# A change to a kernel

A Trainium2 kernel in raw Bass. Each change is traced through the code before it is run; then its result is given, and at the end why.

## The inputs

From the reference program:

~~~python
D_MODEL = 1024
BATCH = 1
SEQ = 256
DEPTH = 1
EPS = 1e-6
CONV_WIDTH = 4
N_BRANCHES = 3
GMLP_WIDTH = D_MODEL
GMLP_GROUPS = 8
GMLP_GROUP_DIM = GMLP_WIDTH // GMLP_GROUPS
GMLP_CHUNK = 128
LRU_WIDTH = D_MODEL
LRU_HEADS = 8
LRU_HEAD_DIM = LRU_WIDTH // LRU_HEADS
LRU_C = 8.0
SSD_WIDTH = D_MODEL
SSD_HEAD_DIM = 64
SSD_HEADS = SSD_WIDTH // SSD_HEAD_DIM
SSD_GROUPS = 4
SSD_HEADS_PER_GROUP = SSD_HEADS // SSD_GROUPS
SSD_STATE = 128
SSD_CHUNK = 128
SSD_CONV_DIM = SSD_WIDTH + 2 * SSD_GROUPS * SSD_STATE
MLP_HIDDEN = 4 * D_MODEL
GMLP_IN = 2 * GMLP_WIDTH
LRU_IN = 2 * LRU_WIDTH
SSD_IN = SSD_WIDTH + SSD_CONV_DIM + SSD_HEADS
GATE_IN = N_BRANCHES * D_MODEL
D_IN = GMLP_IN + LRU_IN + SSD_IN + GATE_IN
SPLIT_POINTS = (GMLP_IN,
                GMLP_IN + LRU_IN,
                GMLP_IN + LRU_IN + SSD_WIDTH,
                GMLP_IN + LRU_IN + SSD_WIDTH + SSD_CONV_DIM,
                GMLP_IN + LRU_IN + SSD_IN)
HEAD_DIM = 64
ATT_HEADS = 8
D_FF = 2816
def setup_inputs(seed=0):
    out = dict(first_inputs(seed))
    for name, value in second_inputs(seed + 1).items():
        if name != "x":
            out[name + "_2"] = value
    return out
def setup_inputs(seed=0):
    import zlib
    import numpy as np
    out = dict(_drawn_inputs(seed))
    spreads = {}
    factors = {'lru_b_r': 8.0,
     'lru_b_i': 6.653,
     'rwkv_w2_2': 2.798,
     'rwkv_k_k_2': 2.768,
     'rwkv_lnx_w_2': 3.679,
     'rwkv_lnx_b_2': 22.2,
     'ffn2_post_g_2': 3.543,
     'attn_out_g_2': 2.824,
     'rwkv_r_k_2': 2.892}
    for name, (base, spread) in spreads.items():
        noise = np.random.default_rng([zlib.crc32(name.encode()), seed]).standard_normal(out[name].shape)
        drawn = base * np.exp(spread * noise) if base else spread * noise
        out[name] = __import__('jax').numpy.asarray(drawn.astype(out[name].dtype))
    for name, factor in factors.items():
        out[name] = (out[name] * factor).astype(out[name].dtype)
    return out
~~~

## The kernel

This version passes the check below. Parts that the changes do not touch are left out, as marked.

~~~python
from contextlib import ExitStack
import numpy as np
import concourse.bass as bass
from concourse import mybir
F32 = mybir.dt.float32
F32R = mybir.dt.float32r
BF16 = mybir.dt.bfloat16
ALU = mybir.AluOpType
ACT = mybir.ActivationFunctionType
AX_X = mybir.AxisListType.X
P = 128
T = 256
D = 1024
KB = D // P
CH = 128
NCH = T // CH
RING = 4
WRING = 6
# ... lines 19 to 21 left out
SSD_HEADS = 16
# ... lines 23 to 25 left out
HD = 64
# ... lines 27 to 32 left out
RWKV_ORDER = (12, 13, 14, 4, 5, 6, 7, 0, 1, 2, 3, 8, 9, 10, 11)
# ... lines 34 to 63 left out
        self.segs, self.mixed, self.tiles, self.rings, self.before = {}, {}, [], [], []
        self.last, self.turn = {}, 0
# ... lines 66 to 69 left out
        self.last[ring] = len(self.rings)
# ... lines 71 to 78 left out
        self.last, self.turn = {}, 1
# ... lines 80 to 140 left out
OUT_P, MLP_P, FFN1_P, MIX_P, FFN2_P = range(5)
CONST_DMAS = 2
def tiles(n):
    return ((i, i % RING, i // RING) for i in range(n))
def at(eng, i, size=1):
    return bass.ds(i * size, size)
class Steps:
    def __init__(self, eng, sem):
        self.eng, self.sem, self.n = eng, sem, 0
    def do(self, ins):
        ins.then_inc(self.sem, 1)
        self.n += 1
    def settle(self, back=0):
        self.eng.wait_ge(self.sem, self.n - back)
# ... lines 155 to 161 stand in the diff
    "hid_t hid_hi acc_done tok_ev tok_sq tok_sd diag turned op_hi inv_h inv_wide scale_read mean_h x_scaled "
    "x_final "
    "rope_in att_in masks_in padded us_in lora_in lora_mm lora_sig g_ev kk_norm kd_in "
    "l_ex decay_exp bonus_in bonus_mm rope_mm rope_ev "
    "vt_tr vt_ev s_mm s_ev s_red s_exp p_tr p_ev o_mm o_ev o_sq o_sqrt o_fin o_tr "
    "v_tok_mm v_tok_ev kka cb_made cbaq_made y_att_ev prod_mm nt_ev nt_in qb_ev ac_ev qc_ev ct_ev bt_ev "
    "tt_first u_mm u_ev t_ev tt_mm tt_ev bonus_ev y_taken "
    "x_mm x_ev sa_mm sa_ev yy_mm ss_mm ss_ev y_sq y_sqrt y_norm y_fm y_inner out_done"
).split()
def allocate(nc, ctx):
    k = Kit()
    k.nc = nc
    def sb(name, shape, dtype=F32):
        return ctx.enter_context(nc.sbuf_tensor(name, shape, dtype))
# ... lines 176 to 183 left out
    k.tri = sb("tri", [P, P])
# ... lines 185 to 197 left out
    k.arena = sb("arena", [P, arena_floats + 6 * KB * T])
    k.operand = {}
    for n, name in enumerate(("A", "B0", "B1")):
        off = arena_at + 4 * (arena_floats + 2 * n * KB * T)
        k.operand[name] = [
            nc.alloc_sbuf_tensor_at(f"operand_{name}_{part}", [P, KB, T], F32R, offset=off + 4 * h * KB * T)
            for h, part in enumerate(("hi", "lo"))]
    k.slots = [ctx.enter_context(nc.psum_tensor(f"product{i}", [P, 512], F32)) for i in range(RING)]
    k.bank = [ctx.enter_context(nc.psum_tensor(f"bank{i}", [P, 512], F32)) for i in range(4)]
    k.conv_bank = [k.bank[0], k.bank[1], k.bank[3]]
    k.decay_bank = k.bank[0:2] + k.slots[0:2]
# ... lines 209 to 218 left out
    k.before = k.plan.before
# ... lines 220 to 235 left out
        k.act_before[name], n = n, n + blocks
        k.act_after[name] = n
    def region(start, blocks, width=T):
        return k.arena[:, start:start + blocks * width].rearrange("p (b t) -> p b t", b=blocks)
    pad = T + 3
    k.xbc_pad = region(0, 16, pad)
    k.xdt = region(0, NCH, D)
    k.xdec = k.arena[:, 2048:3072]
    k.state = k.arena[:, 3072:4096]
    k.gm_sq = region(0, 8)
    k.xc = region(4144, 16)
    k.z = region(8240, 8)
    k.v = region(10288, 8)
    k.u = region(12336, 8)
# ... lines 250 to 264 stand in the diff
    k.wi = region(1024, 8, P)
    k.gws = region(20528, 8, P)
    k.bs = region(21552, 8, P)
    k.xb = k.z
    k.r = region(4144, 8)
    k.i = region(4144 + 2048, 8)
    k.a = region(0, 8)
    k.t = region(2048, 8)
    k.sq0 = k.v
    k.sq = k.g
    k.f_tok = k.arena[:, 8240:10288].rearrange("p (m n) -> p m n", m=2)
    k.x_tok = k.arena[:, 12336:14384].rearrange("p (m n) -> p m n", m=2)
    k.hid = k.v
    k.sg = k.t
# ... lines 279 to 291 left out
    k.reset = k.arena[:, 10784:11808]
# ... lines 293 to 299 left out
    k.cbaq = k.arena[:, tail + 4096:tail + 12288].rearrange("p (w d b t) -> p w d b t", w=4, d=2, b=AB)
    k.att_v = region(tail, NCH, 512)
    k.att_s = region(tail + 1024, 2, 512)
    k.att_p = region(tail + 2048, 2, 512)
    k.att_o = region(tail + 3072, NCH, 512)
    k.att_mask = region(22048, 2)
    units = lambda start: region(start, 8, RC)
    k.vtok = k.arena[:, 4096:5120].rearrange("p (c b v) -> p c b v", b=AB, c=NRC)
    k.masks = k.arena[:, 5120:6144]
# ... lines 309 to 313 left out
    k.xs, k.sa, k.st = units(0), units(512), units(2048)
    k.ysq = k.arena[:, 2560:3072].rearrange("p (c b v) -> p c b v", b=AB, c=2)
    k.ytok = k.pre[:].rearrange("p c (b v) -> p c b v", b=AB)
    k.lora = k.arena[:, tail + 10240:tail + 11776].rearrange("p (w n) -> p w n", w=3)
# ... lines 318 to 321 left out
class Small:
    def __init__(self, k):
# ... lines 324 to 335 left out
        self.adt = s[:, 384:416]
        self.acs = s[:, 416:448]
# ... lines 338 to 350 left out
def sync_program(k, sp, a, out):
# ... lines 352 to 359 left out
    for part in range(4):
        b2 = slice(2 * part, 2 * part + 2)
        sp.wait_ge(k.s["out_done"], part + 1)
        sp.dma_start(out[:, b2, :], k.x[:, b2, :]).then_inc(k.s["x_in"], 16)
    sp.wait_ge(k.s["x_in"], 96)
def gpsimd_program(k, pool):
    def low_parts(first, last):
        for t in range(first, last):
            slot, w = t % WRING, k.widths[t]
            pool.wait_ge(k.s["hi_ready"], t + 1)
            for part in (slice(0, w // 2), slice(w // 2, w)):
                last = k.nc.gpsimd.tensor_tensor(k.wlo[:, slot, part], k.raw[:, slot, part],
                                                 k.whi[:, slot, part].bitcast(F32), ALU.subtract)
# ... lines 373 to 383 left out
def block_product(k, ps, slot, op, b, blocks):
    n = slice(b * P, (b + 1) * P)
    mm, w_hi, w_lo = k.nc.tensor.matmul, k.whi[:, slot, n], k.wlo[:, slot, n]
    mm(ps, w_hi, op.hi[:, b, :], start=b == 0, stop=False)
    mm(ps, w_hi, op.lo[:, b, :], start=False, stop=False)
    return mm(ps, w_lo, op.hi[:, b, :], start=False, stop=b == blocks - 1)
# ... lines 390 to 406 left out
        last = block_product(k, k.product[n][:, 0:T], t % WRING, op, b, kt)
    last.then_inc(k.s["tiles_used"], 1)
def dense(k, pe, name, after=None, between=None):
# ... lines 410 to 423 left out
def token_product(k, pe, t, op, j, n, order, ready=None):
    mm, slot, b = k.nc.tensor.matmul, t % WRING, j % KB
# ... lines 426 to 430 left out
    for m, half in order:
        tok = slice(m * P, (m + 1) * P)
        hi, lo = op.hi[:, b, tok], op.lo[:, b, tok]
        ps, cols = k.bank[2 * m + half][:], slice(512 * half, 512 * half + 512)
        mm(ps, hi, k.whi[:, slot, cols], start=j == 0, stop=False)
        mm(ps, lo, k.whi[:, slot, cols], start=False, stop=False)
        last = mm(ps, hi, k.wlo[:, slot, cols], start=False, stop=j == n - 1)
# ... lines 438 to 460 left out
def column_sums(k, src, blocks, bank, weights=None):
    for b in range(blocks):
        last = k.nc.tensor.matmul(bank, (weights or k.ones)[:], src[:, b, :], start=b == 0, stop=b == blocks - 1)
    return last
def tensor_program(k, pe):
    s, mm, c = k.s, k.nc.tensor.matmul, Small(k)
    pe.wait_ge(s["consts_in"], 16 * CONST_DMAS)
    norms = [0]
    def rms_sum(norm, b, src):
        pe.wait_ge(s["sq"], KB * norm + b + 1)
        last = mm(k.bank[0][:, 0:T], k.ones[:], src[:, b, :], start=b == 0, stop=b == KB - 1)
# ... lines 472 to 480 left out
        dense(k, pe, name, after=after)
    def sums_between():
        norm = norms[0]
        norms[0] += 1
        def one(b):
            pe.wait_ge(s["sq"], KB * norm + b + 1)
            last = mm(k.slots[0][:, 0:T], k.ones[:], k.sq[:, b, :], start=b == 0, stop=b == KB - 1)
# ... lines 488 to 500 left out
    for b in range(KB):
        mm(ps, k.wdt_hi[:, b, :], op.hi[:, b, :], start=b == 0, stop=False)
        mm(ps, k.wdt_hi[:, b, :], op.lo[:, b, :], start=False, stop=False)
        last = mm(ps, k.wdt_lo[:, b, :], op.hi[:, b, :], start=False, stop=b == KB - 1)
    last.then_inc(s["dt_mm"], 1)
    def dt_by_token(i):
        if i == 1:
            pe.wait_ge(s["dt_scaled"], 1)
            for ch in range(NCH):
# ... lines 510 to 513 left out
    def x_by_token(n):
        ch, half = n // 2, n % 2
        if n >= 2:
            pe.wait_ge(s["xs_ev"], n - 1)
        for b in range(4):
            last = k.nc.tensor.transpose(k.bank[2 + n % 2][:, b * P:(b + 1) * P],
                                         k.xc[:, half * 4 + b, ch * P:(ch + 1) * P], k.ident[:])
        last.then_inc(s["xs_tr"], 1)
    def cb(ch):
        if ch == 0:
            pe.wait_ge(s["xs_ev"], 4)
        else:
            pe.wait_ge(s["b_ev"], 1)
        for g in range(GROUPS):
            tok = slice(ch * P, (ch + 1) * P)
            last = mm(k.bank[3 - ch][:, g * P:(g + 1) * P], k.xc[:, 8 + g, tok], k.xc[:, 12 + g, tok],
                      start=True, stop=True)
        last.then_inc(s["cb_mm"], 1)
    def states(half):
        for g in range(2):
            gg = half * 2 + g
            last = mm(k.bank[(1, 2)[half]][:, g * 256:(g + 1) * 256], k.bt[:, gg * P:(gg + 1) * P],
                      k.xdec[:, gg * 256:(gg + 1) * 256], start=True, stop=True)
        last.then_inc(s["st_mm"], 1)
    def ssd_inputs(i):
        if i == 1:
            pe.wait_ge(s["dt_made"], 2)
            mm(k.bank[1][:, 0:32], k.tri[:], c.adt, start=True, stop=True)
            mm(k.bank[1][:, 32:64], k.ones[:], c.adt, start=True, stop=True).then_inc(s["dt_mm"], 1)
# ... lines 543 to 547 left out
            x_by_token(2)
            x_by_token(3)
        elif i == 5:
            pe.wait_ge(s["xs_ev"], 3)
            for g in range(GROUPS):
                last = k.nc.tensor.transpose(k.bank[2][:, g * P:(g + 1) * P], k.xc[:, 8 + g, 0:P], k.ident[:])
            last.then_inc(s["b_tr"], 1)
        elif i == 6:
            cb(0)
            cb(1)
    dense(k, pe, "u", after=ssd_inputs)
    pe.wait_ge(s["xdec"], 1)
    pe.wait_ge(s["dt_made"], 3)
    states(0)
# ... lines 562 to 591 stand in the diff
        column_sums(k, k.gn_sq[:, 2 * g:2 * g + 2, :], 2, k.bank[g // 2][:, (g % 2) * T:(g % 2 + 1) * T]).then_inc(s["gn_mm"], 1)
    pe.wait_ge(s["act_out"], k.act_after["v"])
    pe.wait_ge(s["y_ev"], 8)
    column_sums(k, k.v, KB, k.bank[2][:, 0:T]).then_inc(s["v_stat_mm"], 1)
    dense(k, pe, "gt")
    pe.wait_ge(s["v_sq"], 2)
    column_sums(k, k.gm_sq, KB, k.bank[3][:, 0:T]).then_inc(s["v_stat_mm"], 1)
    dense(k, pe, "gate_c")
    def v_by_token(n):
        ch, half = n // 2, n % 2
        if n >= 2:
            pe.wait_ge(s["v_ev"], n - 1)
        for b in range(4):
            last = k.nc.tensor.transpose(k.bank[n % 2][:, b * P:(b + 1) * P],
                                         k.v[:, half * 4 + b, ch * P:(ch + 1) * P], k.ident[:])
        last.then_inc(s["v_tr"], 1)
    def mix(n):
        if n >= 2:
            pe.wait_ge(s["op_ready"], k.made["y_a"].base + 2 * n - 2)
        for g in (2 * n, 2 * n + 1):
            for ch in range(NCH):
                last = mm(k.bank[n % 2][:, (g % 2) * T + ch * P:(g % 2) * T + (ch + 1) * P],
# ... lines 614 to 633 left out
    def recurrent_gates(b):
# ... lines 635 to 639 left out
        mm(k.bank[2 + b % 2][:, 0:T], k.wr[:, b, :], k.xb[:, b, :], start=True, stop=True)
        mm(k.bank[2 + b % 2][:, T:512], k.wi[:, b, :], k.xb[:, b, :], start=True, stop=True).then_inc(s["ri_mm"], 1)
# ... lines 642 to 649 left out
    def stream_scale():
        for m in range(2):
            pe.wait_ge(s["inv_h"], 1)
            last = mm(k.slots[0][:, T + m * P:T + (m + 1) * P], c.inv[:, m:m + 1].to_broadcast([P, P]), k.ident[:],
                      start=True, stop=True)
        last.then_inc(s["inv_wide"], 1)
    def mixed(name, order, between=None, scale=False):
# ... lines 657 to 661 left out
        for kind, j in m.order[LEAD:]:
# ... lines 663 to 667 left out
            else:
                if scale and slot == m.slot[first] + LEAD + 2:
                    stream_scale()
                if between and slot == m.slot[first] + LEAD + 3:
                    pe.wait_ge(s["scale_read"] if scale else s["rms_sqrt"], 1 if scale else norms[0])
# ... lines 673 to 678 left out
    mixed("ffn1", BY_TOKENS, sums_between(), scale=True)
# ... lines 680 to 682 left out
    def lora(which, src, banks, half=None):
        rows = slice(0, P) if half is None else slice(64 * half, 64 * half + 64)
        for b in range(AB):
            last = mm(banks[b // 2][:, (b % 2) * T:(b % 2 + 1) * T], k.lora[rows, which, b * P:(b + 1) * P],
                      src[rows, :], start=True, stop=True)
        return last
    def by_head(out, lhs, rhs, start=True, stop=True):
        for rows in (slice(0, HD), slice(HD, P)):
            last = mm(out[rows], lhs[rows], rhs[rows], start=start, stop=stop)
# ... lines 692 to 708 left out
    def turn_pairs(pairs):
        for n in pairs:
            for b in (2 * n, 2 * n + 1):
                last = mm(k.bank[n][:, (b % 2) * T:(b % 2 + 1) * T], k.pre[:, 2, 0:P], k.qkv[:, b, :],
                          start=True, stop=True)
            last.then_inc(s["rope_mm"], 1)
    def behind_qkv(i):
        if i == 0:
            pe.wait_ge(s["lora_sig"], 16)
            pe.wait_ge(s["kk_norm"], 1)
            for ch in range(NCH):
                for b in range(AB):
                    last = mm(k.bank[0][:, 8 * ch + 2 * b:8 * ch + 2 * b + 2], k.kk_sq[:, b, ch * P:(ch + 1) * P],
# ... lines 722 to 726 left out
        if i == 3:
            pe.wait_ge(s["kk_norm"], 6)
            for ch in range(NCH):
# ... lines 730 to 742 left out
        if i == 7:
            pe.wait_ge(s["v_tok_ev"], 2)
            pe.wait_ge(s["bonus_in"], 1)
            for b in range(AB):
                last = mm(k.bank[2 + b // 2][:, (b % 2) * T:(b % 2 + 1) * T], k.blk[:], k.bonus[:, b, :],
# ... lines 748 to 758 left out
    for ch in range(NCH):
# ... lines 760 to 763 left out
    def scores(h):
# ... lines 765 to 767 left out
        for it in range(NCH):
            last = mm(k.score_bank[:, it * T:(it + 1) * T], k.qkv[q:q + 64, h // 2, it * P:(it + 1) * P],
                      k.qkv[q:q + 64, 4 + h // 2, :], start=True, stop=True)
        last.then_inc(s["s_mm"], 1)
    def turned_probabilities(h):
# ... lines 773 to 775 left out
        for jt in range(NCH):
            for it in range(NCH):
# ... lines 778 to 780 left out
    def weighted_values(h):
        pe.wait_ge(s["p_ev"], h + 1)
        for it in range(NCH):
            for jt in range(NCH):
                last = mm(k.prob_bank[:, it * 64:it * 64 + 64],
                          k.att_p[:, h % 2, jt * T + it * P:jt * T + (it + 1) * P],
                          k.att_v[:, jt, h * 64:h * 64 + 64], start=jt == 0, stop=jt == NCH - 1)
# ... lines 788 to 798 left out
    def attention_by_feature():
        pe.wait_ge(s["o_fin"], 1)
        for b in range(AB):
            chunks = k.slots[2 + b // 2][:, (b % 2) * T:(b % 2 + 1) * T].rearrange("p (c t) -> p c t", c=NRC)
            for ch in range(NCH):
# ... lines 804 to 818 left out
    def heads(bank, u, lhs, rhs, start=True, stop=True, shared=False):
        for rows in (slice(0, HD), slice(HD, P)):
            last = mm(bank[rows, u * RC:(u + 1) * RC], lhs[rows], rhs[rows], start=start, stop=stop,
# ... lines 822 to 988 left out
    last = seg.n if last is None else last
# ... lines 990 to 1001 left out
def make_operand(k, v, steps, name, first, src, scalar=None):
# ... lines 1003 to 1006 left out
    for b in range(n + 1):
# ... lines 1008 to 1013 left out
        if b > 0:
            steps.settle(1 if b < n else 0)
            hi, lo = op.hi[:, first + b - 1, :].bitcast(F32), op.lo[:, first + b - 1, :]
            if scalar is None:
                ins = k.nc.vector.tensor_tensor(lo, src[b - 1], hi, ALU.subtract)
            else:
                ins = k.nc.vector.scalar_tensor_tensor(lo, src[b - 1], scalar(b - 1), hi, ALU.mult, ALU.subtract)
# ... lines 1021 to 1025 left out
def conv(k, v, steps, piece, bank, src, dst, w, n_blocks, done):
    pair = [(bank[:, j * T:(j + 1) * T], 2 * piece + j) for j in range(2)]
    v.wait_ge(k.s["taps"], done[1] + 1)
    for tap in range(1, 4):
        for part, b in pair:
            if tap > 1:
                steps.settle(1)
            steps.do(k.nc.vector.scalar_tensor_tensor(dst[:, b, :] if tap == 3 else part, src[:, b, tap:tap + T],
                                                      col(k, w, tap * n_blocks + b), part, ALU.mult, ALU.add))
# ... lines 1035 to 1047 left out
def merged_sum(k, v, steps, gate):
    op = k.made["merged"]
    v.wait_ge(k.s["tiles_used"], op.free)
    def write(i, t, j, q, product):
# ... lines 1052 to 1058 left out
        steps.do(k.nc.vector.tensor_tensor(op.lo[:, i, :], product, op.hi[:, i, :].bitcast(F32), ALU.subtract))
# ... lines 1060 to 1063 left out
def vector_program(k, v):
    s, c, nv = k.s, Small(k), k.nc.vector
    st = Steps(v, s["step_v"])
# ... lines 1067 to 1073 left out
    for b in range(KB):
        if b == 0:
            v.wait_ge(s["x_in"], 16)
        if b == 4:
            v.wait_ge(s["hi_ready"], 1)
            nv.tensor_tensor(k.wlo[:, 0, :], k.raw[:, 0, :], k.whi[:, 0, :].bitcast(F32),
                             ALU.subtract).then_inc(s["lo_ready"], 1)
            v.wait_ge(s["x_half"], 16)
        v.wait_ge(s["op_hi"], b + 1)
        nv.scalar_tensor_tensor(op.lo[:, b, :], k.x[:, b, :], col(k, "norm_mix_g", b), op.hi[:, b, :].bitcast(F32),
                                ALU.mult, ALU.subtract).then_inc(s["op_ready"], 1)
# ... lines 1085 to 1094 left out
    def ssd_conv(p):
        conv(k, v, st, p, k.conv_bank[p % 3], k.xbc_pad, k.xc, "ssd_conv_w", 16, ("conv_done", p))
# ... lines 1097 to 1109 left out
    st.do(nv.tensor_tensor(k.wdt_lo[:], k.wdt[:], k.wdt_hi[:].bitcast(F32), ALU.subtract))
# ... lines 1111 to 1116 left out
    for ch in range(NCH):
# ... lines 1118 to 1128 left out
    st.do(nv.tensor_scalar(c.um, c.u, 1.0, None, ALU.subtract))
    st.do(nv.reciprocal(c.ru, c.u))
    st.settle(1)
    st.do(nv.tensor_tensor(c.d, c.e, c.um, ALU.subtract))
# ... lines 1133 to 1141 left out
    for ch in range(NCH):
        st.do(nv.scalar_tensor_tensor(c.adt[:, ch * 16:ch * 16 + 16], c.sp[:, ch * 16:ch * 16 + 16], -1.0,
# ... lines 1144 to 1150 left out
    st.do(nv.tensor_copy(c.acs, k.bank[1][:, 0:32]))
    st.settle()
    st.do(nv.tensor_tensor(c.dz, k.bank[1][:, 32:48], c.acs[:, 0:16], ALU.subtract))
    st.settle()
    v.sem_inc(s["dt_made"], 1)
    for n in range(4):
        ch, half = n // 2, n % 2
        if n == 0:
            vector_to_scalar(k, v, "u", 3, 5)
        elif n == 2:
            vector_to_scalar(k, v, "u", 5, 6)
        v.wait_ge(s["xs_tr"], n + 1)
        dt = c.sp[:, ch * 16 + half * 8:ch * 16 + half * 8 + 8].unsqueeze(2).to_broadcast([P, 8, 64])
        nv.tensor_tensor(k.xdt[:, ch, half * 512:half * 512 + 512].rearrange("p (h q) -> p h q", h=8),
                         k.bank[2 + n % 2][:].rearrange("p (h q) -> p h q", h=8), dt,
                         ALU.mult).then_inc(s["xs_ev"], 1)
    vector_to_scalar(k, v, "u", 6, 7)
    v.wait_ge(s["xs_ev"], 2)
    v.wait_ge(s["sp_act"], 3)
# ... lines 1170 to 1211 stand in the diff
    def group_norm(half):
        v.wait_ge(s["gn_sqrt"], half + 1)
        st.do(nv.reciprocal(k.gn_rs[:], k.gn_sd[:, half, :]))
        st.settle()
        for b in range(4 * half, 4 * half + 4):
            g = (b // 2) % 2
            st.do(nv.scalar_tensor_tensor(k.z[:, b, :], k.z[:, b, :], col(k, "ssd_norm_g", b),
                                          k.gn_rs[:, g * T:(g + 1) * T], ALU.mult, ALU.mult))
        st.settle()
        v.sem_inc(s["gn_done"], 1)
        make_operand(k, v, st, "y_c", 4 * half, [k.z[:, b, :] for b in range(4 * half, 4 * half + 4)])
    v.wait_ge(s["v_stat_mm"], 1)
    st.do(nv.tensor_scalar(k.rv[:], k.bank[2][:, 0:T], 1.0 / D, None, ALU.mult))
    st.settle()
    for half in range(2):
        h4 = slice(4 * half, 4 * half + 4)
        nv.tensor_tensor(k.v[:, h4, :], k.v[:, h4, :], k.rv[:].unsqueeze(1).to_broadcast([P, 4, T]),
                         ALU.subtract).then_inc(s["v_cent"], 1)
# ... lines 1230 to 1238 left out
    nv.tensor_tensor(k.gws, k.gws, k.tri[:].unsqueeze(1).to_broadcast([P, 8, P]), ALU.mult).then_inc(s["gws"], 1)
# ... lines 1240 to 1242 left out
    def halves(name, first, bank):
# ... lines 1244 to 1250 left out
        nv.tensor_tensor(lo, two, hi.bitcast(F32), ALU.subtract).then_inc(s["op_ready"], 2)
    def mixed_values(n):
        v.wait_ge(s["mix_mm"], n + 1)
        two, bank = slice(2 * n, 2 * n + 2), k.bank[n % 2]
        g4 = bank[:].rearrange("p (g c t) -> p g c t", g=2, c=NCH)
        st.do(nv.tensor_tensor(g4, g4, k.bs[:, two, :].unsqueeze(2).to_broadcast([P, 2, NCH, P]), ALU.add))
# ... lines 1257 to 1276 left out
    def lru(half, step):
        blocks = [slice(4 * half + 2 * n, 4 * half + 2 * n + 2) for n in range(2)]
# ... lines 1279 to 1333 left out
    def lows_of(name, src, gain, b):
        op = k.made[name]
        nv.scalar_tensor_tensor(op.lo[:, b, :], src, gain, op.hi[:, b, :].bitcast(F32), ALU.mult,
                                ALU.subtract).then_inc(s["op_ready"], 1)
# ... lines 1338 to 1353 left out
    def low_of_hidden(m, j):
# ... lines 1355 to 1358 left out
        nv.tensor_tensor(op.lo[:, j % KB, :], k.hid[:, j % KB, :], op.hi[:, j % KB, :].bitcast(F32),
                         ALU.subtract).then_inc(s["op_ready"], 1)
# ... lines 1361 to 1424 left out
    def ffn(kind, late=None):
        m, act = k.mixed[kind], k.act_before[kind]
        v.wait_ge(s["tiles_used"], k.made[m.hidden].free)
        for j in range(FF2):
            for part, kind_ in enumerate(("gate", "up")):
                n, ring = m.slot[kind_, j], (2 * j + part) % RING
                v.wait_ge(s["tiles_used"], m.tile[kind_, j] + 1)
                if part == 0 and j >= 2:
                    v.wait_ge(s["act_out"], act + j - 1)
                nv.tensor_tensor(k.pre[:, ring, :], k.product[n][:, 0:T], k.rs[:], ALU.mult).then_inc(s["evacuated"], 1)
                if part == 0 and j:
                    low_of_hidden(m, j - 1)
                if part == 1:
# ... lines 1438 to 1473 left out
    def shifted_sum(i):
        b, part = RWKV_ORDER[i], k.product[first + i][:, T:2 * T]
        v.wait_ge(s["us_in"], i + 1)
        st.do(nv.scalar_tensor_tensor(part, k.upad[:, b, 0:T], col(k, "rwkv_mu_prev_2", b), part, ALU.mult, ALU.add))
        st.settle()
        nv.scalar_tensor_tensor(k.us[:, b, :], k.upad[:, b, 2:2 + T], col(k, "rwkv_mu_next_2", b), part,
# ... lines 1480 to 1489 left out
    def decay_before():
        st.settle()
        nv.tensor_tensor(wide(k.lx), wide(k.lc), wide(k.lw), ALU.subtract).then_inc(s["l_ex"], 1)
# ... lines 1493 to 1504 left out
    def directed_keys(d):
        v.wait_ge(s["kd_in"], d + 1)
        shifted(15)
        d4 = slice(4 * d, 4 * d + 4)
# ... lines 1509 to 1534 left out
    def decayed_keys():
        v.wait_ge(s["decay_exp"], 2)
        for d in range(2):
            for n in range(2):
                two = slice(4 * d + 2 * n, 4 * d + 2 * n + 2)
# ... lines 1540 to 1556 left out
    bc = lambda x, n: x.unsqueeze(1).to_broadcast([P, n, x.shape[-1]])
# ... lines 1558 to 1611 left out
    def attention_scores(h):
# ... lines 1613 to 1616 left out
        nv.scalar_tensor_tensor(sc, k.score_bank[:], -(HD ** -0.5), wide(k.att_mask), ALU.mult,
                                ALU.subtract).then_inc(s["s_ev"], 1)
# ... lines 1619 to 1621 left out
    def attention_out(h):
# ... lines 1623 to 1627 left out
        nv.tensor_tensor(k.att_o[:, :, h * 64:(h + 1) * 64], k.prob_bank[:, 0:P].rearrange("p (i q) -> p i q", i=2),
                         den.unsqueeze(2).to_broadcast([P, 2, 64]), ALU.mult).then_inc(s["o_ev"], 1)
# ... lines 1630 to 1641 left out
    def attention_norm():
# ... lines 1643 to 1646 left out
        nv.tensor_tensor(o, o, sm[:, 160:176].unsqueeze(2).to_broadcast([P, 16, 64]), ALU.mult).then_inc(s["o_fin"], 1)
    def attention_lows():
        op = k.made["y_mix"]
        for b in range(AB):
            v.wait_ge(s["y_att_ev"], 2 * (b // 2) + 2)
            nv.scalar_tensor_tensor(op.lo[:, b, :], k.slots[2 + b // 2][:, (b % 2) * T:(b % 2 + 1) * T],
                                    col(k, "attn_out_g_2", b), op.hi[:, b, :].bitcast(F32), ALU.mult,
                                    ALU.subtract).then_inc(s["op_ready"], 1)
# ... lines 1655 to 1657 left out
    stack8 = k.stack[:].unsqueeze(1).to_broadcast([P, 8, RC])
    def masked(dst, bank, mask):
        return nv.tensor_tensor(by_way(dst), by_way(units(bank)), k.levels[:, :, mask, :].unsqueeze(2).to_broadcast([P, 2, AB, RC]), ALU.mult)
# ... lines 1661 to 1663 left out
    def first_products(j):
# ... lines 1665 to 1670 left out
        nv.tensor_tensor(by_way(k.ttc[j]), by_way(nt), k.levels[:, :, 0, :].unsqueeze(2).to_broadcast([P, 2, AB, RC]),
# ... lines 1672 to 1690 left out
    def new_state(j):
        v.wait_ge(s["ss_mm"], j + 1)
        w = wt[:, :, j].unsqueeze(2).to_broadcast([P, 8, RC])
# ... lines 1694 to 1708 left out
    def y_norm(n, stage):
# ... lines 1710 to 1712 left out
        wide4 = lambda x: x.unsqueeze(3).to_broadcast([P, 2, AB, RC])
# ... lines 1714 to 1718 left out
        elif stage == 1:
            st.do(nv.tensor_tensor(y, y, wide4(mean), ALU.subtract))
# ... lines 1721 to 1739 left out
    def rwkv_outputs(n, b):
        op, two = k.made["y_mix"], slice(b, b + 2)
# ... lines 1742 to 1753 left out
        last = nv.tensor_tensor(lo, y, hi.bitcast(F32), ALU.subtract)
# ... lines 1755 to 1822 left out
    last = seg.n if last is None else last
# ... lines 1824 to 1828 left out
def scalar_function(k, act, name, func, dst, bias=None, first=0):
    base = k.act_before[name]
    def work(i, j, q):
        o = dst[:, at(act, i), :].rearrange("p o t -> p (o t)")
        src = k.pre[:, (base + first + j) % RING, :]
        if bias is None:
            ins = k.nc.scalar.activation(o, src, func)
        else:
            c = COLS[bias[0]] + bias[1]
            ins = k.nc.scalar.activation(o, src, func, bias=k.cols[:, bass.ds(i + c, 1)])
        ins.then_inc(k.s["act_out"], 1)
    return work
def scalar_program(k, act, a):
    s, c, na = k.s, Small(k), k.nc.scalar
    st = Steps(act, s["step_a"])
# ... lines 1844 to 1851 left out
    for half in range(2):
        act.wait_ge(s["x_half" if half else "x_in"], 16)
        for b in range(4 * half, 4 * half + 4):
            f(op.hi[:, b, :], k.x[:, b, :], ACT.Copy, scale=col(k, "norm_mix_g", b)).then_inc(s["op_hi"], 1)
        first_high(half)
    norms = [0]
    def root(bank):
        norms[0] += 1
        act.wait_ge(s["rms_mm"], norms[0])
        f(k.sd[:], bank[:, 0:T], ACT.Sqrt, bias=k.eps[:, 0:1], scale=1.0 / D).then_inc(s["rms_sqrt"], 1)
# ... lines 1862 to 1870 left out
    for dst, name in ((k.gws, "gmlp_w"), (k.bs, "gmlp_b"), (k.blk[:], "blk"), (k.stack[:], "stack"),
                      (k.ident[:], "ident"), (k.tri[:], "tri"), (k.wdt[:], "w_dt"), (c.dtb_alog, "dt_rows")):
        act.dma_start(dst, a[name]).then_inc(s["late_in"], 16)
    root(k.bank[0])
    def first_taps(p):
# ... lines 1876 to 1878 left out
        for j in range(2):
            b = 2 * p + j
            last = f(k.conv_bank[p % 3][:, j * T:(j + 1) * T], k.xbc_pad[:, b, 0:T], ACT.Identity,
                     bias=col(k, "ssd_conv_b", b), scale=col(k, "ssd_conv_w", b))
        last.then_inc(s["taps"], 1)
    def silu(p):
        act.wait_ge(s["conv_done"], p + 1)
        two = slice(2 * p, 2 * p + 2)
        f(k.xc[:, two, :], k.xc[:, two, :], ACT.Silu).then_inc(s["ssd_silu"], 1)
# ... lines 1888 to 1894 left out
    f(c.ea, c.alog, ACT.Exp)
# ... lines 1896 to 1903 left out
    act.wait_ge(s["sp_z"], 2)
    st.do(f(c.ab, c.z, ACT.Abs))
    st.settle()
    f(c.e, c.ab, ACT.Exp, scale=-1.0).then_inc(s["sp_act"], 1)
    act.wait_ge(s["dt_made"], 1)
    f(c.ln, c.u, ACT.Ln).then_inc(s["sp_act"], 1)
    scalar_segment(k, act, "v", v_gelu(3), 3, 8)
    u_gelu = lambda n: scalar_function(k, act, "u", ACT.Gelu_apprx_tanh, k.u, None, n)
    scalar_segment(k, act, "u", u_gelu(0), 0, 7)
    act.wait_ge(s["dt_made"], 3)
    f(c.ds, c.dz, ACT.Exp).then_inc(s["sp_act"], 1)
    act.wait_ge(s["b_tr"], 1)
    f(k.bt, k.bank[2][:], ACT.Copy).then_inc(s["b_ev"], 1)
    scalar_segment(k, act, "u", u_gelu(7), 7, 8)
# ... lines 1918 to 1929 stand in the diff
    scalar_segment(k, act, "xb")
    for half in range(2):
        act.wait_ge(s["gn_mm"], 2 * half + 2)
        f(k.gn_sd[:, half, :], k.bank[half][:], ACT.Sqrt, bias=k.eps[:, 0:1], scale=1.0 / 256).then_inc(s["gn_sqrt"], 1)
    for half in range(2):
        h4 = slice(4 * half, 4 * half + 4)
        act.wait_ge(s["v_cent"], half + 1)
        f(k.gm_sq[:, h4, :], k.v[:, h4, :], ACT.Square).then_inc(s["v_sq"], 1)
    scalar_segment(k, act, "gt", scalar_function(k, act, "gt", ACT.Gelu_apprx_tanh, k.gt))
    act.wait_ge(s["v_stat_mm"], 2)
    f(k.sd[:], k.bank[3][:, 0:T], ACT.Sqrt, bias=k.eps[:, 0:1], scale=1.0 / D).then_inc(s["v_sqrt"], 1)
    for b in range(KB):
        act.wait_ge(s["v_scaled"], b + 1)
        f(k.v[:, b, :], k.v[:, b, :], ACT.Identity, bias=col(k, "gmlp_ln_b", b)).then_inc(s["v_norm"], 1)
    def lru_taps(n):
# ... lines 1945 to 1947 left out
        for j in range(2):
            b = 2 * n + j
            last = f(k.bank[n % 2][:, j * T:(j + 1) * T], k.xb_pad[:, b, 0:T], ACT.Identity,
                     bias=col(k, "lru_conv_b", b), scale=col(k, "lru_conv_w", b))
# ... lines 1952 to 1963 left out
        ch, half = n // 2, n % 2
# ... lines 1965 to 1972 left out
    for b in range(KB):
# ... lines 1974 to 1977 left out
        f(k.r[:, b, :], k.bank[2 + b % 2][:, 0:T], ACT.Sigmoid, bias=col(k, "lru_b_r", b)).then_inc(s["ri_sig"], 1)
        i = k.bank[2 + b % 2][:, T:512]
        f(i, i, ACT.Sigmoid, bias=col(k, "lru_b_i", b)).then_inc(s["ri_sig"], 1)
    def lru_decay(half):
# ... lines 1982 to 1985 left out
        h4 = slice(4 * half, 4 * half + 4)
        for b in range(4 * half, 4 * half + 4):
            na_a = f(k.a[:, b, :], k.r[:, b, :], ACT.Exp, scale=c.nsp8[:, b:b + 1])
            na_t = f(k.bank[b // 2][:, (b % 2) * T:(b % 2 + 1) * T], k.r[:, b, :], ACT.Tanh,
                     scale=c.psp8[:, b:b + 1])
# ... lines 1991 to 1996 left out
        for bank in k.bank[2 * half:2 * half + 2]:
# ... lines 1998 to 2016 left out
    def token_norm(p, src, order):
        first = {}
        for i, (m, half) in enumerate(order):
# ... lines 2020 to 2022 left out
            if m not in first:
                st.do(f(c.ms[:, m:m + 1], a1, ACT.Identity, bias=k.eps[:, 0:1], scale=1.0 / D))
                first[m] = st.n
            else:
                act.wait_ge(s["step_a"], first[m])
                f(c.sd[:, m:m + 1], a1, ACT.Sqrt, bias=c.ms[:, m:m + 1], scale=1.0 / D).then_inc(s["tok_sd"], 1)
    finals, hid_done = [0], [0]
    def high_of_stream(name, gain):
        op = k.made[name]
        act.wait_ge(s["tiles_used"], op.free)
        for b in range(KB):
            act.wait_ge(s["x_final"], finals[0] + b + 1)
            f(op.hi[:, b, :], k.x[:, b, :], ACT.Copy, scale=col(k, gain, b)).then_inc(s["op_hi"], 1)
# ... lines 2036 to 2044 left out
    for b in range(KB):
        if b % 2 == 0:
            act.wait_ge(s["turned"], 4 * OUT_P + b // 2 + 1)
        f(op.hi[:, b, :], k.slots[b // 2][:, (b % 2) * T:(b % 2 + 1) * T], ACT.Copy,
          scale=col(k, "norm_mlp_g", b)).then_inc(s["op_hi"], 1)
# ... lines 2050 to 2054 left out
    for kind, j in m.order:
# ... lines 2056 to 2058 left out
        if kind == "up":
# ... lines 2060 to 2063 left out
            f(k.pre[:, j % RING, :], k.product[n][:, 0:T], ACT.Relu).then_inc(s["act_out"], 1)
# ... lines 2065 to 2074 left out
    for b in range(KB):
        if b % 2 == 0:
            act.wait_ge(s["turned"], 4 * MLP_P + b // 2 + 1)
        f(k.x[:, b, :], k.slots[b // 2][:, (b % 2) * T:(b % 2 + 1) * T], ACT.Copy,
          scale=col(k, "final_norm_g", b)).then_inc(s["x_final"], 1)
# ... lines 2080 to 2085 left out
    f(k.sd[:], k.sd[:], ACT.Sqrt, bias=k.eps[:, 0:1]).then_inc(s["rms_sqrt"], 1)
# ... lines 2087 to 2116 left out
    def shift_first(i):
        b = RWKV_ORDER[i]
        act.wait_ge(s["padded"], i + 1)
        f(k.product[first + i][:, T:2 * T], k.upad[:, b, 1:T + 1], ACT.Copy, scale=sm[:, b:b + 1]).then_inc(s["us_in"], 1)
    def sigmoids(dst, made, bias):
        act.wait_ge(s["lora_mm"], made)
        for n in range(8):
            f(dst[:, n, :], k.bank[n // 2][:, (n % 2) * T:(n % 2 + 1) * T], ACT.Sigmoid,
              bias=col(k, bias, n)).then_inc(s["lora_sig"], 1)
    rate = float(np.exp(-0.5))
    for i in range(15):
# ... lines 2128 to 2137 left out
        elif i == 9:
            shifted(7)
            for b in range(AB):
                last = f(k.kk_sq[:, b, :], k.us[:, 4 + b, :], ACT.Square, scale=col(k, "rwkv_k_k_2", b))
            last.then_inc(s["kk_norm"], 1)
        elif i == 10:
            for b in range(AB):
                last = f(k.kk[:, b, :], k.us[:, 4 + b, :], ACT.Copy, scale=col(k, "rwkv_k_k_2", b))
        elif i == 11:
            sigmoids(k.ia, 2, "rwkv_a0_2")
        elif i == 13:
            act.wait_ge(s["lora_sig"], 16)
            for d in range(2):
                for b in range(AB):
                    last = f(k.kd[:, 4 * d + b, :], k.ia[:, 4 * d + b, :], ACT.Identity, bias=sm[:, 16 + b:17 + b],
                             scale=col(k, "rwkv_k_a_2", b))
                last.then_inc(s["kd_in"], 1)
    for i in range(12):
        scalar_segment(k, act, "qkv", None, i, i + 1)
        if i == 0:
            act.wait_ge(s["l_ex"], 1)
            f(k.en, k.lc, ACT.Exp, scale=rate).then_inc(s["decay_exp"], 1)
        elif i == 1:
            f(k.lx, k.lx, ACT.Exp, scale=-rate).then_inc(s["decay_exp"], 1)
            act.wait_ge(s["kk_norm"], 3)
            f(sm[:, 224:240], sm[:, 208:224], ACT.Sqrt).then_inc(s["kk_norm"], 1)
        elif i == 2:
            act.wait_ge(s["kk_norm"], 5)
            f(k.kk_wide.rearrange("p n (h q) -> p (n h) q", q=HD),
              sm[:, 240:256].unsqueeze(2).to_broadcast([P, 16, HD]), ACT.Copy).then_inc(s["kk_norm"], 1)
# ... lines 2168 to 2174 left out
        elif i == 4:
            act.wait_ge(s["decay_exp"], 1)
            f(k.lc, k.lc, ACT.Exp, scale=-rate).then_inc(s["decay_exp"], 1)
# ... lines 2178 to 2182 left out
    for ch in range(NCH):
        act.wait_ge(s["vt_tr"], ch + 1)
        f(k.att_v[:, ch, :], k.slots[ch][:], ACT.Copy).then_inc(s["vt_ev"], 1)
    def attention_exp(h):
        act.wait_ge(s["s_red"], h + 1)
        for it in range(NCH):
            x = k.att_s[:, h % 2, it * T:(it + 1) * T]
            last = f(x, x, ACT.Exp, bias=sm[:, 80 + 2 * h + it:81 + 2 * h + it], scale=-1.0,
# ... lines 2191 to 2204 left out
    def attention_root():
        act.wait_ge(s["o_sq"], 1)
        f(sm[:, 144:160], sm[:, 128:144], ACT.Sqrt, bias=k.eps[:, 0:1], scale=1.0 / HD).then_inc(s["o_sqrt"], 1)
    def attention_highs():
        op = k.made["y_mix"]
        act.wait_ge(s["o_tr"], 1)
        for b in range(AB):
            f(op.hi[:, b, :], k.slots[2 + b // 2][:, (b % 2) * T:(b % 2 + 1) * T], ACT.Copy,
              scale=col(k, "attn_out_g_2", b)).then_inc(s["y_att_ev"], 1)
    def y_root(n):
        c0 = 256 + 32 * n
        act.wait_ge(s["y_sq"], n + 1)
        f(sm[:, c0 + 16:c0 + 24], sm[:, c0 + 8:c0 + 16], ACT.Sqrt, bias=k.eps[:, 1:2],
          scale=1.0 / HD).then_inc(s["y_sqrt"], 1)
# ... lines 2219 to 2277 left out
def second_constants():
# ... lines 2279 to 2291 left out
        before = (s < r) if d == 0 else (s > r)
# ... lines 2293 to 2295 left out
    return {
        "rope_cos": np.cos(ang), "rope_sin": np.sin(ang), "rope_turn": turn,
        "att_mask": logs.reshape(NCH, P, T).transpose(1, 0, 2),
# ... lines 2299 to 2331 left out
def layouts(i):
    w = i["w_in"][0]
    o_z, o_xbc, o_dt = 4096, 5120, 7168
    h = {
# ... lines 2336 to 2339 left out
        "x_tok": i["x"][0].reshape(NCH, P, D).transpose(1, 0, 2),
# ... lines 2341 to 2365 left out
    h["tri"] = (r[:, None] <= r[None, :]).astype(np.float32)
# ... lines 2367 to 2382 left out
~~~

## The check

Each version is built for the chip and then run in the instruction-level simulator with its race detector on. The run must end, and the outputs must be finite and agree with the reference within bounds. A version can fail by a data race, a semaphore race, a deadlock, NaN or inf, wrong values, a read of memory that it has not written, or a refusal by the build. The simulator fills memory that was never written with NaN and refuses most reads of bytes that still belong to an earlier tile. The race detector takes semaphore waits and drains, with what follows from them, as order. Queue order serves between TensorE's matmuls and transposes, except in the row-tile case below; on another engine it does not order a compute instruction's write after an earlier compute instruction's read, whatever the distance. It also counts as data races, when nothing orders them, two engines on one PSUM bank and 32-partition quadrant, reads included; two matmuls from different row tiles of one tiling mode into one bank and quadrant; and two Pool instructions in which different Q7 cores both read or both write the same 16 partitions, the cores being counted from each operand's start partition. A wait on an engine's compute instruction covers its earlier compute instructions. Most reads of SBUF or PSUM bytes last written under another tensor's name are refused, padding included.

## Change 1, to the kernel above

~~~diff
--- before.py
+++ after.py
@@ -155,7 +155,7 @@
 SMALL_EVENTS = (
     "x_in x_half consts_in late_in lru_w_in step_v step_a sq rms_mm rms_sqrt hi_ready lo_ready tiles_used evacuated "
     "act_out op_ready zeroed taps ssd_silu conv_done dt_mm dt_scaled sp_z sp_act dt_made "
-    "xs_tr xs_ev b_tr b_ev cb_mm cbm xdec st_mm st_ev rb_mm e_min e_exp ex_exp mt ce y_mm y_ev "
+    "xs_tr xs_ev b_tr b_ev cb_mm cbm xdec st_mm st_ev rb_mm e_exp ex_exp mt ce y_mm y_ev "
     "yz gn_sq gn_mm gn_sqrt gn_done "
     "v_stat_mm v_cent v_sq v_sqrt v_scaled v_norm v_tr v_ev gws mix_mm "
     "lru_conv ri_mm ri_sig gated_in lru_at lru_q lru_sqrt "
@@ -250,15 +250,16 @@
     k.xb_pad = region(2048, 8, pad)
     k.gt = region(14384, 8)
     k.g = region(16432, 8)
-    k.mt = region(16432, 2)
-    k.ex = region(16432 + 512, 2, P)
-    k.ce = region(16432 + 768, 2, P)
+    by_pair = lambda start, width: k.arena[:, start:start + 4 * width].rearrange("p (n h t) -> p n h t", n=2, h=2)
+    k.mt = by_pair(16432, T)
+    k.ex = by_pair(16432 + 1024, P)
+    k.ce = by_pair(16432 + 1536, P)
+    k.e = by_pair(14384, T)
     k.gn_sq = k.gt
     k.vt = region(4144, NCH, D)
     k.m = region(18480, 8)
     k.cbm = region(18480, NCH * GROUPS, P)
     k.bt = k.arena[:, 18480 + 1024:18480 + 1536]
-    k.e = region(18480 + 1536, 2)
     k.gn_rs = k.arena[:, 18480:18480 + 512]
     k.gn_sd = region(18480 + 1024, 2, 512)
     k.wr = region(0, 8, P)
@@ -562,30 +563,34 @@
     pe.wait_ge(s["cbm"], 2)
     states(1)
     pe.wait_ge(s["st_ev"], 2)
-    def rb(h):
-        if h >= 4:
-            pe.wait_ge(s["e_min"], h - 3)
-            pe.wait_ge(s["ex_exp"], h - 3)
-        for ch in range(NCH):
-            last = mm(k.decay_bank[h % 4][:, ch * P:(ch + 1) * P],
-                      c.adt[:, ch * 16 + h:ch * 16 + h + 1].to_broadcast([P, P]), k.tri[:],
-                      start=True, stop=True)
+    def rb(n):
+        if n >= 4:
+            pe.wait_ge(s["e_exp"], n - 3)
+        for i in range(2):
+            h = 2 * n + i
+            for ch in range(NCH):
+                last = mm(k.decay_bank[n % 4][:, i * T + ch * P:i * T + (ch + 1) * P],
+                          c.adt[:, ch * 16 + h:ch * 16 + h + 1].to_broadcast([P, P]), k.tri[:],
+                          start=True, stop=True)
         last.then_inc(s["rb_mm"], 1)
     pe.wait_ge(s["evacuated"], k.segs["u"].start + 8)
     rb(0)
     rb(1)
-    for h in range(SSD_HEADS):
-        if h + 2 < SSD_HEADS:
-            rb(h + 2)
-        b, q = h // 2, 64 * (h % 2)
-        y = k.bank[2 + b % 2]
-        if h % 2 == 0 and b >= 2:
-            pe.wait_ge(s["y_ev"], b - 1)
-        pe.wait_ge(s["ce"], h + 1)
-        mm(y[q:q + 64, 0:P], k.xdt[:, 0, h * 64:h * 64 + 64], k.mt[:, h % 2, 0:P], start=True, stop=True)
-        mm(y[q:q + 64, P:T], k.xdt[:, 1, h * 64:h * 64 + 64], k.mt[:, h % 2, P:T], start=True, stop=False)
-        mm(y[q:q + 64, P:T], k.state[:, h * 64:h * 64 + 64], k.ce[:, h % 2, :], start=False,
-           stop=True).then_inc(s["y_mm"], 1)
+    for n in range(SSD_HEADS // 2):
+        if n + 2 < SSD_HEADS // 2:
+            rb(n + 2)
+        y = k.bank[2 + n % 2]
+        if n >= 2:
+            pe.wait_ge(s["y_ev"], n - 1)
+        pe.wait_ge(s["mt"], n + 1)
+        for i in range(2):
+            h, q = 2 * n + i, 64 * i
+            mm(y[q:q + 64, 0:P], k.xdt[:, 0, h * 64:h * 64 + 64], k.mt[:, n % 2, i, 0:P], start=True, stop=True)
+            mm(y[q:q + 64, P:T], k.xdt[:, 1, h * 64:h * 64 + 64], k.mt[:, n % 2, i, P:T], start=True, stop=False)
+            if i == 0:
+                pe.wait_ge(s["ce"], n + 1)
+            last = mm(y[q:q + 64, P:T], k.state[:, h * 64:h * 64 + 64], k.ce[:, n % 2, i, :], start=False, stop=True)
+        last.then_inc(s["y_mm"], 1)
     dense(k, pe, "xb")
     for g in range(GROUPS):
         pe.wait_ge(s["gn_sq"], g + 1)
@@ -1170,42 +1175,31 @@
     nv.tensor_tensor(k.xdec.rearrange("p (h q) -> p h q", h=16), k.xdt[:, 0, :].rearrange("p (h q) -> p h q", h=16),
                      c.ds.unsqueeze(2).to_broadcast([P, 16, 64]), ALU.mult).then_inc(s["xdec"], 1)
     vector_to_scalar(k, v, "u", 7, 8)
+    cbm = k.cbm.rearrange("p (g c) t -> p g c t", c=NCH)
     for ch in range(NCH):
         v.wait_ge(s["cb_mm"], ch + 1)
-        nv.tensor_tensor(k.cbm[:, ch * 4:ch * 4 + 4, :], k.bank[3 - ch][:].rearrange("p (g t) -> p g t", g=4),
+        nv.tensor_tensor(cbm[:, :, ch, :], k.bank[3 - ch][:].rearrange("p (g t) -> p g t", g=4),
                          k.tri[:].unsqueeze(1).to_broadcast([P, 4, P]), ALU.mult).then_inc(s["cbm"], 1)
     v.wait_ge(s["cbm"], 2)
-    cbm = k.cbm.rearrange("p (c g) t -> p c g t", c=NCH)
-    def least(h):
-        v.wait_ge(s["rb_mm"], h + 1)
-        if h >= 2:
-            v.wait_ge(s["e_exp"], h - 1)
-        for ch in range(NCH):
-            last = nv.tensor_scalar(k.e[:, h % 2, ch * P:(ch + 1) * P], k.decay_bank[h % 4][:, ch * P:(ch + 1) * P],
-                                    c.acs[:, ch * 16 + h:ch * 16 + h + 1], 0.0, ALU.subtract, ALU.min)
-        last.then_inc(s["e_min"], 1)
     def y_out(b):
-        v.wait_ge(s["y_mm"], 2 * b + 2)
+        v.wait_ge(s["y_mm"], b + 1)
         nv.scalar_tensor_tensor(k.xc[:, b, :], k.xc[:, b, :], col(k, "ssd_d", b), k.bank[2 + b % 2][:, 0:T],
                                 ALU.mult, ALU.add).then_inc(s["y_ev"], 1)
         v.wait_ge(s["y_ev"], b + 1)
         nv.tensor_tensor(k.z[:, b, :], k.z[:, b, :], k.xc[:, b, :], ALU.mult).then_inc(s["yz"], 1)
-    least(0)
-    for h in range(SSD_HEADS):
-        if h + 1 < SSD_HEADS:
-            least(h + 1)
-        g = h // 4
-        v.wait_ge(s["e_exp"], h + 1)
-        if h >= 2:
-            v.wait_ge(s["y_mm"], h - 1)
-        nv.tensor_tensor(k.mt[:, h % 2, :].rearrange("p (c t) -> p c t", c=NCH),
-                         k.e[:, h % 2, :].rearrange("p (c t) -> p c t", c=NCH), cbm[:, :, g, :],
+    for n in range(SSD_HEADS // 2):
+        g = n // 2
+        if n >= 2:
+            v.wait_ge(s["y_mm"], n - 1)
+        v.wait_ge(s["ex_exp"], n + 1)
+        nv.tensor_tensor(k.ce[:, n % 2], k.xc[:, 12 + g, P:T].unsqueeze(1).to_broadcast([P, 2, P]), k.ex[:, n % 2],
+                         ALU.mult).then_inc(s["ce"], 1)
+        v.wait_ge(s["e_exp"], n + 1)
+        nv.tensor_tensor(k.mt[:, n % 2], k.e[:, n % 2],
+                         cbm[:, g].rearrange("p c t -> p (c t)").unsqueeze(1).to_broadcast([P, 2, T]),
                          ALU.mult).then_inc(s["mt"], 1)
-        v.wait_ge(s["ex_exp"], h + 1)
-        v.wait_ge(s["mt"], h + 1)
-        nv.tensor_tensor(k.ce[:, h % 2, :], k.xc[:, 12 + g, P:T], k.ex[:, h % 2, :], ALU.mult).then_inc(s["ce"], 1)
-        if h % 2 == 1 and h >= 3:
-            y_out(h // 2 - 1)
+        if n:
+            y_out(n - 1)
     y_out(7)
     nv.memset(k.xb_pad[:, :, 0:3], 0.0)
     vector_evacuate(k, v, "xb", padded(k.xb_pad))
@@ -1918,12 +1912,22 @@
     for half in range(2):
         act.wait_ge(s["st_mm"], half + 1)
         f(k.state[:, half * 512:half * 512 + 512], k.bank[(1, 2)[half]][:], ACT.Copy).then_inc(s["st_ev"], 1)
-    for h in range(SSD_HEADS):
-        act.wait_ge(s["e_min"], h + 1)
-        if h >= 2:
-            act.wait_ge(s["ce"], h - 1)
-        f(k.ex[:, h % 2, :], k.decay_bank[h % 4][:, P:T], ACT.Exp).then_inc(s["ex_exp"], 1)
-        f(k.e[:, h % 2, :], k.e[:, h % 2, :], ACT.Exp).then_inc(s["e_exp"], 1)
+    for n in range(SSD_HEADS // 2):
+        act.wait_ge(s["rb_mm"], n + 1)
+        if n >= 2:
+            act.wait_ge(s["mt"], n - 1)
+        bank = k.decay_bank[n % 4]
+        for i in range(2):
+            for ch in range(NCH):
+                h, part = ch * 16 + 2 * n + i, slice(ch * P, (ch + 1) * P)
+                st.do(f(k.e[:, n % 2, i, part], bank[:, i * T + ch * P:i * T + (ch + 1) * P], ACT.Relu,
+                        bias=c.acs[:, h:h + 1], scale=-1.0))
+        f(k.ex[:, n % 2], bank[:].rearrange("p (h c t) -> p h c t", h=2, c=NCH)[:, :, 1, :],
+          ACT.Exp).then_inc(s["ex_exp"], 1)
+        st.settle()
+        e = k.e[:, n % 2].rearrange("p h t -> p (h t)")
+        f(e, e, ACT.Exp, scale=-1.0).then_inc(s["e_exp"], 1)
+    act.wait_ge(s["mt"], SSD_HEADS // 2)
     for g in range(GROUPS):
         act.wait_ge(s["yz"], 2 * g + 2)
         f(k.gn_sq[:, 2 * g:2 * g + 2, :], k.z[:, 2 * g:2 * g + 2, :], ACT.Square).then_inc(s["gn_sq"], 1)
~~~

### Trace

1. The hunks in order.
 - The event list drops `e_min`.
 - The arena views `mt`, `ex`, `ce` and `e` become pair views of shape [P, 2, 2, width], and `e` moves to 14384.
 - PE: `rb(n)` fills a whole `decay_bank[n % 4]` with two heads. The y loop runs 8 pairs with one `y_mm` per pair and waits on `mt` and `ce`.
 - DVE: `cbm` is laid out by group then chunk, `least` goes, `ce` and `mt` are made for two heads at once, and `y_out(b)` waits `y_mm >= b + 1`.
 - ACT: four Relu steps, one Exp into `ex`, a settle, one Exp over `e`, then a wait on `mt` 8 before `gn_sq`.

2. Space in the arena, in floats. `mt` takes 16432 to 17456. `ex` starts at 17456 and takes 512, to 17968. `ce` starts at 17968 and takes 512, to 18480, exactly where `cbm` begins (18480 to 19504). `bt` follows to 20016. `e` takes 14384 to 15408, inside `gt` (14384 to 16432), while `u` ends at 14384. No two live views overlap, and no allocation grows.

3. Do earlier accesses to the newly covered bytes stay ordered? `mt`, `ex` and `ce` now cover all of `k.g`, which is also `k.sq`. ACT first writes `ex` and `e` after `rb_mm >= 1`. That increment comes from PE after every earlier norm matmul, and a wait on a compute instruction covers the engine's earlier compute instructions. DVE writes `ce` after `ex_exp >= 1`, so the same order reaches it. The printed lines show no earlier use of 14384 to 15408.

4. Later use of `e`'s bytes: `k.gn_sq = k.gt`, and ACT writes it with Square. Could Square land while DVE still reads `e` for pair 6 or 7? The new line `act.wait_ge(s["mt"], SSD_HEADS // 2)` stands before the Squares, and `mt` 8 comes after all eight reads. It also implies `e_exp` 8, so ACT's own in-place Exps are complete. `gn_rs` over `cbm` is written after `gn_sqrt`, which follows `gn_mm`, `gn_sq` and so `mt` 8. Closed.

5. PSUM for `rb`. Pair 0 uses bank 0, pair 1 bank 1, pair 2 slot 0, pair 3 slot 1, pair 4 bank 0 again, pair 7 slot 1. Columns are `i * T + ch * P`: 0, 128, 256, 384, each 128 wide, so 512 fp32 fill one bank. Each matmul has start=True and none accumulates, so clearing the bank's bits is harmless, as the Trainium skill's PSUM page describes. Before `rb(0)`, PE waits for `st_ev` 2 and for the evacuation of `u`, which free bank 1 and the slots. `rb(4)` waits `e_exp >= 1`; that Exp follows the four Relus and the `ex` Exp that read bank 0 in pair 0. `rb(7)` waits `e_exp >= 4`, which covers pair 3. DVE no longer reads these banks, so dropping `e_min` leaves no reader unguarded.

6. After the loop, `dense(k, pe, "xb")` may write slots 0 and 1, last read by ACT for pairs 6 and 7. PE's final pair waits `mt >= 8`, DVE waited `e_exp >= 8` for it, and that covers those reads.

7. The y banks. Pair 0 goes to bank 2, pair 1 to bank 3, pair 2 to bank 2 after `y_ev >= 1`, pair 7 to bank 3 after `y_ev >= 6`, which is the read by `y_out(5)`. Banks 2 and 3 were freed by `cbm` 2 and `st_ev` 2. Is the accumulation sound? Per head, columns 0:P finish, then P:T starts and the state product adds to it directly. The second head starts at partition 64, in other quadrants, so its start clears nothing of the first. All use 128 contraction rows, hence one row tile.

8. SBUF reuse over pairs. At n=2 DVE waits `y_mm >= 1`, so PE has read `mt` and `ce` slot 0. ACT at n=2 waits `mt >= 1`; DVE issues `ce` before `mt`, so this covers the reads of both `ex` slot 0 and `e` slot 0. At n=7 the values are `y_mm >= 6` and `mt >= 6`, both referring to pair 5 in slot 1. PE reads `mt` after `mt >= n + 1`, and `ce` after `ce >= n + 1`, placed before the first state product; i=1 comes behind it.

9. ACT's own hazards. The four Relus use `st.do`, and `st.settle()` comes before the in-place Exp, closing the read after write. The bias `c.acs[:, h:h + 1]` with h = ch*16 + 2n + i reaches column 31 at n=7; `acs` is 32 columns wide and DVE settled its copy before `dt_made` 3, which ACT waited for. `step_a` grows by 32, but the printed waits use `st.n`.

10. Values. Relu gives max(acs - x, 0), and Exp with scale -1 gives exp(min(x - acs, 0)), equal to the old result. `ex` takes `[:, :, 1, :]` of "p (h c t)": columns 128 to 255 and 384 to 511, chunk 1 of each head, shape [P, 2, 128] on both sides. Old group h // 4 equals n // 2. `cbm[:, :, ch, :]` is [P, 4, 128], and `cbm[:, g]` is [P, 2, 128] contiguous, so its flattening to 256 and broadcast are legal. `ce` multiplies C at `12 + g`, while `y_out` only alters xc blocks 0 to 7.

11. Deadlock? PE pair 0 runs `rb(2)`, then waits `mt` 1, which needs only `rb_mm` 1 through ACT. DVE n=1 makes `mt` 2, then `y_out(0)` waits `y_mm` 1, already enabled by `mt` 1 and `ce` 1. PE n=2 needs `e_exp` 1 and `y_ev` 1. DVE n=7 ends with `y_out(6)`, then `y_out(7)` waits `y_mm` 8, the final total. The xb padding memset follows that wait, so `state` and `xdec` are free. ACT's wait for `mt` 8 follows its eighth Exp. No cycle appears.

12. The totals of `y_mm`, `mt`, `ce`, `rb_mm`, `ex_exp` and `e_exp` halve to 8. The printed waits on them match. The `lru_w_in` load is left out, and nothing printed ties it to an old total.

13. Engine legality: Relu and the `ex` Exp read PSUM and write SBUF fp32, and the DVE products into `ce` and `mt` have both inputs in SBUF from partition 0. The riskiest new access is `gn_sq` over `e`, closed by the `mt` 8 wait. The forecast is a pass.

Verdict before the run: it passes the check (chance of passing: 92 in 100).

### Result

The version passed the check. It also gave the right result on a Trainium2 chip.

## Why change 1 passed

A near version failed with a data race:

~~~text
RaceCondition: Single-core race (core 0)
WRITE(arena) without proper synchronization with prior op READ(arena) which is DVE instruction #151, but this WRITE is only synchronized with DVE instructions through #147.
Prior Instruction I-4007 : DVE TensorTensor wait:S[e_exp]>=7 out=[dt.float32@arena_set+16432:[[34880, 128], [1, 512]]] in=[dt.float32@arena_set+14384:[[34880, 128], [1, 512]], dt.float32@arena_set+19248:[[34880, 128], [0, 2], [1, 256]]] op=AluOpType.mult  update:S[mt]++1
[cut]
~~~

From that version to this one:

~~~diff
--- before.py
+++ after.py
@@ -1928,4 +1928,5 @@
         e = k.e[:, n % 2].rearrange("p h t -> p (h t)")
         f(e, e, ACT.Exp, scale=-1.0).then_inc(s["e_exp"], 1)
+    act.wait_ge(s["mt"], SSD_HEADS // 2)
     for g in range(GROUPS):
         act.wait_ge(s["yz"], 2 * g + 2)
~~~

The easiest place to break is the new home of `k.e`. `by_pair(14384, T)` puts it on floats 14384 to 15408, inside `k.gt`, which is also `k.gn_sq`. In the old layout `e` stood at 18480 + 1536, clear of `gt`.

After its loop ACT writes `gn_sq`. For g = 0 the Square covers 14384 to 14896, exactly `e` slot 0. Its own wait, `yz >= 2`, is met by `y_out(1)`, issued in DVE's trip n = 2. ACT's last wait on DVE in the loop is `mt >= 6`, at n = 7. Neither covers the products of pairs 6 and 7, which still read `e`.

The near version lacks only `act.wait_ge(s["mt"], SSD_HEADS // 2)`. Its message names the DVE product that waits `e_exp>=7` and reads `arena_set+14384`, 512 wide: pair 6, slot 0. Each DVE trip from n = 1 issues four instructions, so #147 is pair 5's `mt` and #151 is pair 6's. "Only synchronized through #147" is therefore `mt >= 6`. The message does not print the writer; likely it is the first `gn_sq` Square. The added wait for 8 covers both remaining reads. The deciding rule comes from the check's statement and the message: a write over bytes another engine reads needs a semaphore wait that reaches that read.

The trace in hindsight. The forecast was right. Step 4 decided it: it asked whether Square could land while DVE reads `e` for pair 6 or 7, and closed it with the `mt` 8 wait; step 13 named the same access. Steps 3 and 12 rest partly on left-out lines: earlier use of the arena bytes, and the `lru_w_in` load. The pass settles both doubts for the simulator, and the chip run gave the right result.

To carry over. When a scratch buffer is moved onto bytes that a later stage writes, check that the later writer waits for the last reader of every ring slot, since the loop's own reuse waits stop two trips short.
